# A change to a kernel

A Trainium2 kernel in raw Bass. Each change is traced through the code before it is run; then its result is given, and at the end why.

## The inputs

From the reference program:

~~~python
D_MODEL = 1024
BATCH = 1
SEQ = 128
DEPTH = 2
DEC_BATCH = 1
DEC_SEQ = 512
PAST_LEN = 128
GRID_W = 64
N_EVEN = (DEPTH + 1) // 2
N_ODD = DEPTH // 2
N_ATTN_LAYERS = N_EVEN
N_MOD = 6
EPS = 1e-6
CONV_WIDTH = 512
CONV_KERNEL = 31
N_HEADS = 8
N_KV_HEADS = 2
HEAD_DIM = 64
ATTN_WIDTH = N_HEADS * HEAD_DIM
KV_WIDTH = N_KV_HEADS * HEAD_DIM
Q_BLOCK = 128
ROPE_THETA = 10000.0
FOURIER_GROUPS = 4
FOURIER_GROUP_DIM = 128
FOURIER_WIDTH = FOURIER_GROUPS * FOURIER_GROUP_DIM
SHORT_WIDTH = 512
SHORT_KERNEL = 3
EVEN_IN = 2 * CONV_WIDTH + ATTN_WIDTH + 2 * KV_WIDTH
EVEN_OUT = CONV_WIDTH + ATTN_WIDTH
ODD_IN = FOURIER_WIDTH + 3 * SHORT_WIDTH
ODD_OUT = FOURIER_WIDTH + SHORT_WIDTH
PEER_HEADS = 8
PEER_KEYS = 128
PEER_EXPERTS = PEER_KEYS * PEER_KEYS
PEER_QDIM = 256
PEER_HALF = PEER_QDIM // 2
PEER_TOPK = 16
PEER_TOKEN_BLOCK = 128
kernel_name = 'hybrid_diffusion_prefix_trunk_step'
~~~

The reference program's inputs, by name, type and shape:

~~~text
x_prompt: float32 [1, 128, 1024]
x_sample: float32 [1, 512, 1024]
cache_k: float32 [1, 1, 128, 2, 64]
cache_v: float32 [1, 1, 128, 2, 64]
c: float32 [1, 1024]
c_ctx: float32 [1024]
w_mod: float32 [2, 1024, 6144]
b_mod: float32 [2, 6144]
norm_mix_g: float32 [2, 1024]
norm_ffn_g: float32 [2, 1024]
w_in_even: float32 [1, 1024, 1792]
w_out_even: float32 [1, 1024, 1024]
conv_dw_w: float32 [1, 31, 512]
conv_dw_b: float32 [1, 512]
conv_ln_g: float32 [1, 512]
conv_ln_b: float32 [1, 512]
q_norm_g: float32 [1, 64]
k_norm_g: float32 [1, 64]
w_in_odd: float32 [1, 1024, 2048]
w_out_odd: float32 [1, 1024, 1024]
short_conv_w: float32 [1, 3, 512]
peer_wq: float32 [2, 1024, 2048]
peer_keys: float32 [2, 8, 2, 128, 128]
peer_u: float32 [2, 16384, 1024]
peer_v: float32 [2, 16384, 1024]
final_norm_g: float32 [1024]
~~~

## The kernel

This version passes the check below. Parts that the changes do not touch are left out, as marked.

~~~python
from contextlib import ExitStack
import numpy as np
import concourse.bass as bass
from concourse import mybir
F32 = mybir.dt.float32
U32 = mybir.dt.uint32
ALU = mybir.AluOpType
ACT = mybir.ActivationFunctionType
AX = mybir.AxisListType.X
P = 128
D = 1024
DC = D // P
# ... lines 13 to 15 left out
EXPERTS = KEYS * KEYS
EPS = 1e-6
# ... lines 18 to 23 stand in the diff
LATE = 4
WEIGH = 6
# ... lines 26 to 28 left out
CONVK = 31
CW_ROWS = CONVK + 3
PAD = CONVK // 2
HD = 64
QK = 640
BOX = 1024
BOXES = 2
CTX, SMP = 0, 1
# ... lines 37 to 42 stand in the diff
         (1, SMP): {"start": 12, "norm": 1, "f": 2, "f_end": 4, "cv": 4, "cv_end": 4, "Y": 1, "ff": 1, "out": (1, 2),
# ... lines 44 to 49 stand in the diff
              (2, ("gb", 1)), (5, ("cv", 3)), (7, ("cv", 3)), (3, ("gb", 3)))
ROWS = HEADS * TOPK
# ... lines 52 to 57 left out
def plan_boxes():
    keys = []
    def mod(l, part):
        if part == 0:
            keys.append(("condT", l))
        if l:
# ... lines 64 to 73 stand in the diff
            if g == SMP:
                keys.append(("ckT", g))
# ... lines 76 to 87 left out
        for q, (lo, hi) in enumerate(PARTS[g]):
# ... lines 89 to 117 left out
def plan_weights():
    order = []
# ... lines 120 to 134 stand in the diff
        for q, (lo, hi) in enumerate(PARTS[g]):
            for s in range(4):
# ... lines 137 to 155 stand in the diff
    weights = plan_weights()
    y_prompt, y_sample, new_k, new_v = outs
    with ExitStack() as ctx:
        def sb(name, shape, dt=F32):
            return ctx.enter_context(nc.sbuf_tensor(name, shape, dt))
        def sem(name):
            return ctx.enter_context(nc.semaphore(name))
        def dram(name, shape):
            return nc.dram_tensor(name, shape, F32, kind="Internal").ap()
        modrow = dram("modrow", [2, 2, 6, D])
# ... lines 166 to 169 left out
        ident = sb("ident", [P, P])
        ones = sb("ones", [P, P])
        dft_ch = sb("dft_ch", [P, 2 * P])
        rope = sb("rope", [P, 4, 2, 32])
        iota16 = sb("iota16", [P, 16])
        eye4 = sb("eye4", [P, QUARTER])
        eps = sb("eps", [P, 1])
# ... lines 177 to 186 stand in the diff
        si = sb("si", [P, 2, TOPK], U32)
        sif = sb("sif", [P, 2, TOPK])
# ... lines 189 to 208 left out
        XM = sb("XM", [P, 4, D])
        HT = sb("HT", [P, 4096])
        CAT = sb("CAT", [P, 4096])
        BC = sb("BC", [P, 3, D])
        AR = sb("AR", [P, 7300])
        st = sb("st", [P, 64])
        ps_v = ctx.enter_context(nc.psum_tensor("ps_v", [P, D], F32))
# ... lines 216 to 221 stand in the diff
        vsum_done = sem("vsum_done")
        idx_v_done = sem("idx_v_done")
        w_v_done = sem("w_v_done")
        acc_free = sem("acc_free")
        s_landed = [sem("s_landed0"), sem("s_landed1")]
        topk_done = sem("topk_done")
        negmax_done = sem("negmax_done")
        exp_done = sem("exp_done")
        gelu_done = sem("gelu_done")
        w_done = sem("w_done")
        diag_done = sem("diag_done")
        h_landed = sem("h_landed")
        h_ready = sem("h_ready")
        seg_landed = sem("seg_landed")
        x_new = sem("x_new")
        ss_done = sem("ss_done")
        y_new = sem("y_new")
        x_stored = sem("x_stored")
        fg_landed = sem("fg_landed")
        dve_chain = sem("dve_chain")
# ... lines 242 to 248 stand in the diff
            if name not in named:
                named[name] = sem(name)
            return named[name]
        def wait(eng, s, n, use=""):
            if isinstance(n, int):
                if n > 0:
                    eng.wait_ge(s, n)
            else:
                n.loop.wait(s, n, use)
# ... lines 258 to 307 left out
        def rate(l, g, name, at=None):
# ... lines 309 to 315 left out
        def fill(pe, key):
            box, use = boxes[key]
            if use:
                pe.wait_ge(box_free[box], use)
            return ps_box[box]
        def filled(ins, key):
            ins.then_inc(box_ready[boxes[key][0]], 1)
        def take(eng, key):
            box, use = boxes[key]
            eng.wait_ge(box_ready[box], use + 1)
            return ps_box[box]
        def give(ins, key):
            ins.then_inc(box_free[boxes[key][0]], 1)
# ... lines 329 to 338 stand in the diff
            slot, _, before = weights[key]
            if before is not None and before[0][0] == "wmod":
                sp.wait_ge(S("wmod_read", before[0][1]), before[0][2] + 1)
# ... lines 342 to 349 stand in the diff
            return P * len(BLOCKS[g])
        def ht(g):
            return HT[:, 0:8 * tokens(g)].rearrange("p (c t) -> p c t", c=8)
# ... lines 353 to 380 left out
        gain = CAT[:, 2304:2304 + QK]
        rt1 = CAT[:, 2944:3264]
        rt2 = CAT[:, 3264:3584]
        cw_raw = CAT[0:CW_ROWS, 3584:4096]
# ... lines 385 to 387 left out
        def h_tile(b):
            return CAT[:, (b % 2) * D:(b % 2) * D + D]
        def apart(l, g, q):
            return l == 0 and q == 0
        def h2_tile(l, g, b):
            return CAT[:, D:2 * D] if apart(l, g, 0 if b < PARTS[g][0][1] else 1) else XM[:, b, :]
# ... lines 394 to 400 stand in the diff
            return AR[:, at:at + 4 * P * (hi - lo)].rearrange("p (c t) -> p c t", c=4)
# ... lines 402 to 433 left out
        def mod_at(l, part, what):
            n = P * (MOD_SLICES[part][1] - MOD_SLICES[part][0])
            at = 16 + 2560 * part + {"row": 0, "bias": n, "gain": 2 * n}[what]
# ... lines 437 to 475 stand in the diff
            def mix_in(l, g):
                bc_in(l, g)
                x_in(l, g)
            def bc_in(l, g):
                load_bc(l, g, 1, 0, "bc_in")
                load_bc(l, g, 0, 1, "bc_in")
            def x_in(l, g):
                for b in range(len(BLOCKS[g])):
                    if l == 1:
                        src = xb[BLOCKS[g][b]]
# ... lines 486 to 507 stand in the diff
                        sp.dma_start(v_t[:, 0, :], T["cache_v"][0, 0].rearrange("t v d -> t (v d)")).then_inc(S("cache_in"), 16)
            def kv_out():
# ... lines 510 to 531 stand in the diff
            def prep(l, g, q):
                lo, hi = PARTS[g][q]
# ... lines 534 to 557 left out
            def load_seg(seg, l, g):
                sp.dma_start(x_seg[:, :], xa[index(seg)]).then_inc(seg_landed, 16)
                sp.dma_start(g_seg[:, :], modrow[l, g, 5].partition_broadcast(P)).then_inc(seg_landed, 16)
            def store_seg(seg, l):
                if l == 0:
                    wait(sp, x_new, seg + 1)
                    sp.dma_start(xb[index(seg)], x_seg[:, :]).then_inc(x_stored, 16)
                else:
                    wait(sp, y_new, seg - 4)
                    dst = y_prompt[0] if isinstance(seg, int) and seg == 5 else y_sample[0].rearrange("(b p) d -> b p d", p=P)[index(seg - 6)]
                    sp.dma_start(dst, t_seg[:, :]).then_inc(x_stored, 16)
                wait(sp, x_stored, 16 * (seg + 1))
            def segment(seg, l, g, l_before):
                load_h(seg + 1)
# ... lines 572 to 587 stand in the diff
            even_in(SMP)
            out_in(0, SMP, 0)
# ... lines 590 to 594 left out
            prep_end(0, SMP, 1)
# ... lines 596 to 602 stand in the diff
                mod_out(1, part)
# ... lines 604 to 674 left out
                gather_v(79, 7, k)
# ... lines 676 to 682 stand in the diff
                    seg, r = place
# ... lines 684 to 714 left out
            def cond(l):
                pe.wait_ge(S("cond_in", l), 32)
                box = fill(pe, ("condT", l))
                filled(nc.tensor.transpose(box[:, 0:16], cond_raw, ident[0:16, 0:16]), ("condT", l))
# ... lines 719 to 736 stand in the diff
                box = fill(pe, ("cwT", l, g))
# ... lines 738 to 741 left out
            def turn_h(l, g, name, ready, q=None):
                for b in range(*((0, len(BLOCKS[g])) if q is None else PARTS[g][q])):
                    pe.wait_ge(S(ready, l, g), b + 1)
                    box = fill(pe, (name, l, g, b))
                    src = h_tile(b) if name == "hT" else h2_tile(l, g, b)
                    for c in range(DC):
                        last = nc.tensor.transpose(box[:, c * P:(c + 1) * P], src[:, c * P:(c + 1) * P], ident[:, :])
                    filled(last, (name, l, g, b))
                    rows(rate(l, g, "norm") if q is None else rate(l, g, "norm2", q))
            def proj_t(out, w, col, h):
# ... lines 752 to 758 stand in the diff
                for c in range(4):
                    wv = weight(pe, ("win", 0, g, c // 2))
                    wg = weight(pe, ("win", 0, g, 2 + c // 2))
                    box = fill(pe, ("vg", g, c))
# ... lines 763 to 770 stand in the diff
                    pe.wait_ge(S("cache_dup"), 1)
                    box = fill(pe, ("ckT", g))
# ... lines 773 to 775 left out
                def project(b):
# ... lines 777 to 782 left out
                    filled(last, ("qkv", g, b))
                project(0)
# ... lines 785 to 790 stand in the diff
                    for c in range(4):
                        nc.tensor.transpose(box[:, c * P:(c + 1) * P], rot[:, c * P:(c + 1) * P], ident[:, :])
# ... lines 793 to 795 left out
            def attend(g, b, beside=lambda h: None, cut=lambda h: None):
# ... lines 797 to 842 left out
            def odd_a(g):
# ... lines 844 to 846 left out
                for name, c in ODD_STEPS:
                    box = fill(pe, (name, g, c))
                    first = {"fT": 0, "cv": 4, "gb": 2}[name]
                    last = proj_t(box[:, 0:t], weight(pe, ("win", 1, g, first + c // 2)), (c % 2) * P, h)
                    if name == "cv":
                        last = proj_t(box[:, 512:512 + t], weight(pe, ("win", 1, g, 6 + c // 2)), (c % 2) * P, h)
# ... lines 853 to 858 stand in the diff
                for b in range(nb):
                    box = fill(pe, ("Y", g, b))
# ... lines 861 to 893 left out
            def scores(l, g, q, first=0, end=8):
# ... lines 895 to 897 left out
                for s in range(first, end):
# ... lines 899 to 909 left out
                    for j in range(2):
                        n = 2 * s + j
                        given(pe, ("q", l, g, q, n))
                        box = fill(pe, ("sc", l, g, q, n))
                        for b in range(hi - lo):
# ... lines 915 to 928 stand in the diff
            scores(0, CTX, 0, 0, 2)
# ... lines 930 to 954 left out
                pe.sem_inc(box_ready[boxes[("mod", 1, part)][0]], 1)
                pe.sem_inc(box_free[boxes[("mod", 1, part)][0]], 1)
# ... lines 957 to 993 left out
        def _(act):
            per_seg = {(w_done, "spread"): (8, 0), (diag_done, "spread"): (32, -4), (topk_done, "spread"): (8, 1),
                      (vsum_done, "spread"): (32, -4), (w_done, "gelu"): (8, -2), (w_done, "exps"): (8, -2),
# ... lines 997 to 1003 stand in the diff
                return (dst[QUARTER * e:QUARTER * e + QUARTER].rearrange("p (c q) -> p q c", q=4)[:, q, :],
# ... lines 1005 to 1041 left out
            def rows(n):
                for _ in range(n):
                    seg, r = place
                    place[1] += 1
                    i, h = seg * 8 + r // TOPK, r // TOPK
                    if r % TOPK == LATE and not (isinstance(i, int) and i == 0):
                        late(seg, i, h)
                    if r % TOPK == V_LAG:
                        if not (isinstance(i, int) and i == 0):
                            spread_weights(i - 1)
                        if h == 1 and (seg if isinstance(seg, int) else seg.loop.lo) >= 6:
                            seg_square(seg - 1)
                    if r % TOPK == 12:
                        spread_indices(i, h)
                    if r == ROWS - 1 and not (isinstance(seg, int) and seg == 9):
                        take_h(seg + 1)
# ... lines 1058 to 1075 left out
            def next_segment(h):
                if h == LAST_HEAD:
                    rows(ROWS - place[1])
# ... lines 1079 to 1084 stand in the diff
                dst = cw if l == 0 else cw_odd
                act.wait_ge(S("xm_in", l, g), 16 * len(BLOCKS[g]))
                give(nc.scalar.activation(dst, box[:, 0:4 * rows].rearrange("p (c r) -> p c r", c=4), ACT.Copy), ("cwT", l, g))
            def norm(l, g, name, q=None):
                lo, hi = (0, len(BLOCKS[g])) if q is None else PARTS[g][q]
                at = 0 if name == "hT" else 12
# ... lines 1091 to 1095 left out
                for b in range(lo, hi):
                    if name == "hT" and b >= 2:
                        box, use = boxes[("hT", l, g, b - 2)]
                        act.wait_ge(box_ready[box], use + 1)
                    junk = h_tile(b) if q is None else CAT[:, b * D:(b + 1) * D]
                    chain(nc.scalar.activation(junk, XM[:, b, :], ACT.Square, accum_out=st[:, at + b:at + b + 1]))
                    nc.scalar.activation(st[:, at + 4 + b:at + 5 + b], st[:, at + b:at + b + 1], ACT.Sqrt, bias=eps[:, 0:1],
                                         scale=1.0 / D).then_inc(S("rms", name, l, g), 1)
                    if b > lo:
                        h_sb(l, g, name, b - 1, q)
                        rows(n)
# ... lines 1107 to 1113 stand in the diff
            def even_a(g):
                t = tokens(g)
                for c in range(4):
                    box = take(act, ("vg", g, c))
                    if c >= 2:
                        given(act, ("vg", g, c - 2))
                    nc.scalar.activation(small(c)[:, 0:t], box[:, 512:512 + t], ACT.Sigmoid).then_inc(S("sig", g), 1)
                    rows(rate(0, g, "vg"))
                rows(rate(0, g, "vg_end"))
# ... lines 1123 to 1240 left out
            def third(seg, l, g):
                scores(l, g, 0, 2, 3)
                stored(act, l, g, 0, 2)
                load_s(seg * 8 + 2, 2)
# ... lines 1245 to 1252 stand in the diff
            conv_norm(CTX, 0)
            norm(0, CTX, "h2T", 0)
# ... lines 1255 to 1324 left out
        def _(dve):
# ... lines 1326 to 1328 left out
                      (ss_done, ""): (1, -5), **{(s, ""): (256, 16) for s in u_landed}}
# ... lines 1330 to 1336 stand in the diff
                h, k = r // TOPK, r % TOPK
# ... lines 1338 to 1340 left out
                nc.vector.tensor_tensor_reduce(u_ring[:, k % NU, :], u_ring[:, k % NU, :], h_cur[:, :], 1.0, 0.0,
                                               ALU.mult, ALU.add, act_v[:, h % 2, k:k + 1]).then_inc(dots_done, 1)
            def diagonal(i, c):
# ... lines 1344 to 1347 left out
                nc.vector.tensor_tensor(w_diag[:, c, :, :], w_v[:, 4 * c:4 * c + 4].unsqueeze(2).to_broadcast([P, 4, QUARTER]),
                                        eye4[:, :].unsqueeze(1).to_broadcast([P, 4, QUARTER]), ALU.mult).then_inc(diag_done, 1)
# ... lines 1350 to 1402 left out
            def rows(n):
                for _ in range(n):
                    seg, r = place
                    place[1] += 1
                    dot(seg, r)
                    i, h, static = seg * 8 + r // TOPK, r // TOPK, isinstance(seg, int)
                    if r % TOPK == WEIGH and not (static and i == 0):
                        weigh(i - 1, h - 1)
                    if r % TOPK in DIAG_AT:
                        c = DIAG_AT.index(r % TOPK)
                        of = i - 1 if c < 2 else i - 2
                        if not (static and of < 0):
                            diagonal(of, c)
                    if r == TOPK + V_LAG and not (static and seg == 0):
                        seg_end(seg - 1, int(seg > 5) if static else seg.loop.lo // 5)
                    if r % TOPK == TOPK - 1 and (h < 6 or not (static and seg == 9)):
                        topk(seg + (h + 2) // 8, (h + 2) % 8)
# ... lines 1420 to 1432 left out
            def mod_slice(l, part, s, box):
                first = MOD_SLICES[part][0]
# ... lines 1435 to 1443 stand in the diff
                    dve.wait_ge(S("mod_taken", l), s + 1)
                    for j in range(2):
                        row = mod_at(l, part, "row")[32 * j:32 * j + 2, at:at + P]
                        gain = mod_at(l, part, "gain")[32 * j:32 * j + 2, P * (s % 4):P * (s % 4) + P]
# ... lines 1448 to 1458 stand in the diff
                if q is None:
                    dve.wait_ge(S("bc_in", l, g), 32)
                else:
                    dve.wait_ge(S("bc_ffn", l, g), 32)
                    if not apart(l, g, q):
                        dve.wait_ge(S("xa_out", l, g), 16 * hi)
                for b in range(lo, hi):
                    dve.wait_ge(S("rms", name, l, g), b + 1)
                    r = st[:, at + 8 + b:at + 9 + b]
                    chain(nc.vector.reciprocal(r, st[:, at + 4 + b:at + 5 + b]))
                    dst = h_tile(b) if name == "hT" else h2_tile(l, g, b)
# ... lines 1470 to 1476 stand in the diff
                nc.vector.memset(u[:, :, PAD + t:], 0.0)
                for c in range(4):
                    dve.wait_ge(S("sig", g), c + 1)
# ... lines 1480 to 1485 stand in the diff
            def dup(src, g):
                dst = kdup.rearrange("p (v e d) -> p v e d", v=2, e=2)
                for e in range(2):
                    last = nc.vector.tensor_copy(dst[:, :, e, :], src.rearrange("p (v d) -> p v d", v=2))
# ... lines 1490 to 1495 stand in the diff
                    box, use = boxes[("ckT", g)]
                    dve.wait_ge(box_ready[box], use + 1)
                for b in range(len(BLOCKS[g])):
                    given(dve, ("qkv", g, b))
                    chain(nc.vector.tensor_tensor(nrm, raw[:, 0:QK], raw[:, 0:QK], ALU.mult))
                    nc.vector.tensor_reduce(st[:, 24:34], heads(nrm), AX, ALU.add).then_inc(S("qk_ss", g), 1)
# ... lines 1502 to 1505 left out
                    if b:
                        box, use = boxes[("qkT", g, b - 1)]
                        dve.wait_ge(box_ready[box], use + 1)
# ... lines 1509 to 1521 left out
            def conv(g, q, lo, hi):
                first, end = (P * b for b in PARTS[g][q])
                u, out = conv_u(g), conv_out(g)[:, :, first:end]
                done = 4 * CONVK * q
# ... lines 1526 to 1533 stand in the diff
                        if j == 0:
                            ins = nc.vector.tensor_scalar(out[:, c, :], src, cw[:, c, 0:1], cw[:, c, CONVK:CONVK + 1],
                                                          ALU.mult, ALU.add)
                        else:
                            dve.wait_ge(S("conv", g), done + 4 * j + c - 3)
                            ins = nc.vector.scalar_tensor_tensor(out[:, c, :], src, cw[:, c, j:j + 1], out[:, c, :],
                                                                 ALU.mult, ALU.add)
                        ins.then_inc(S("conv", g), 1)
# ... lines 1542 to 1606 left out
            def mix_out(l, g, q):
                lo, hi = PARTS[g][q]
                dve.wait_ge(S("bc_gate", l, g), 16)
                n = 0
                for s in range(4):
                    for b in range(lo, hi):
# ... lines 1613 to 1619 left out
                        if n < 4 * (hi - lo):
                            chain(last)
# ... lines 1622 to 1632 stand in the diff
            topk(0, 0)
# ... lines 1634 to 1695 left out
_INS = ["x_prompt", "x_sample", "cache_k", "cache_v", "c", "c_ctx", "w_mod", "b_mod", "norm_mix_g", "norm_ffn_g",
# ... lines 1697 to 1704 left out
    out = {"ident": np.eye(P), "dft_ch": np.concatenate([c, s], 1), "iota16": np.tile(np.arange(16.0), (P, 1))}
# ... lines 1706 to 1714 left out
    for part, n, scale in ((0, 2, 1), (1, 4, 2)):
# ... lines 1716 to 1726 left out
    given = {name: _np.ascontiguousarray(inputs[name]) for name in _INS}
# ... lines 1728 to 1735 left out
~~~

## The check

Each version is built for the chip and then run in the instruction-level simulator with its race detector on. The run must end, and the outputs must be finite and agree with the reference within bounds. A version can fail by a data race, a semaphore race, a deadlock, NaN or inf, wrong values, a read of memory that it has not written, or a refusal by the build. The simulator fills memory that was never written with NaN and refuses most reads of bytes that still belong to an earlier tile.

## Change 1, to the kernel above

~~~diff
--- before.py
+++ after.py
@@ -18,6 +18,7 @@
 NU = 8
 NV = 8
 NW = 3
+NWA = 9
 WC = 256
 QUARTER = P // 4
 V_LAG = 8
@@ -37,6 +38,9 @@
 BLOCKS = {CTX: [0], SMP: [1, 2, 3, 4]}
 PARTS = {CTX: ((0, 1),), SMP: ((0, 1), (1, 4))}
 MOD_SLICES = ((0, 8), (8, 24))
+FIRST_ORDER = ([("wmod", s) for s in range(8)] + [("win", 0), ("win", 2), ("wmod", 8), ("win", 1), ("win", 3), ("wmod", 9),
+               ("wmod", 10), ("win", 4), ("win", 5), ("win", 6)] + [("wmod", s) for s in range(11, 24)])
+BESIDE_HEAD = ((13, 14), (15, 16), (17, 18), (19, 20), (21, 22), (23,), (), ())
 RATES = {(0, SMP): {"norm": 1, "vg": 5, "vg_end": 2, "qkv": 5, "attend": (3, 3, 3, 3), "conv_norm": (4, 4), "out": (1, 2),
                     "norm2": (1, 1), "slice": (2, 4)},
          (1, CTX): {"norm": 2, "f": 1, "cv": 2, "Y": 1, "ff": 1, "out": (1,), "norm2": (2,), "slice": (4,)},
@@ -44,6 +48,7 @@
                     "norm2": (1, 1), "slice": (2, 4)}}
 MOD_RATE = 2
 LAST_HEAD = 4
+CTX_EARLY = 14
 ODD_STEPS = (("fT", 0), ("fT", 1), ("cv", 0), ("cv", 1), ("fT", 2), ("fT", 3),
              ("gb", 0), ("gb", 1), ("cv", 2), ("cv", 3), ("gb", 2), ("gb", 3))
 ODD_SLICES = ((0, ("fT", 1)), (4, ("cv", 1)), (6, ("cv", 1)), (1, ("fT", 3)),
@@ -64,10 +69,13 @@
             keys.append(("mod", l, part))
     def mix(l, g):
         nb = len(BLOCKS[g])
-        if (l, g) != (0, SMP):
+        if l == 1:
             keys.append(("cwT", l, g))
         for b in range(nb):
             keys.append(("hT", l, g, b))
+        if (l, g) == (0, CTX):
+            keys.append(("modT",))
+            keys.append(("cwT", l, g))
         if l == 0:
             for c in range(4):
                 keys.append(("vg", g, c))
@@ -120,15 +128,15 @@
     def mod(l, part):
         for s in range(*MOD_SLICES[part]):
             order.append((("wmod", l, s), None, 1))
+    def last_use(s, g):
+        return ("vg", g, 1 if s in (0, 2) else 3) if s < 4 else ("qkv", g, len(BLOCKS[g]) - 1)
     def mix(l, g):
-        nb = len(BLOCKS[g])
-        if l == 0:
-            for s, c in ((0, 1), (2, 1), (1, 3), (3, 3)):
-                order.append((("win", l, g, s), ("vg", g, c), 1))
-            for s in (4, 5, 6):
-                order.append((("win", l, g, s), ("qkv", g, nb - 1), 1))
-            if g == CTX:
-                mod(0, 1)
+        if (l, g) == (0, CTX):
+            for kind, s in FIRST_ORDER:
+                order.append((("wmod", 0, s), None, 1) if kind == "wmod" else (("win", 0, CTX, s), last_use(s, CTX), 1))
+        elif l == 0:
+            for s in (0, 2, 1, 3, 4, 5, 6):
+                order.append((("win", l, g, s), last_use(s, g), 1))
         else:
             for s, (name, c) in ODD_SLICES:
                 order.append((("win", l, g, s), (name, g, c), 1))
@@ -137,19 +145,20 @@
                 order.append((("wout", l, g, q, s), ("out", l, g, s, hi - 1), 1))
             for s in range(8):
                 order.append((("wq", l, g, q, s), ("q", l, g, q, 2 * s + 1), 2))
-    mod(0, 0)
     mix(0, CTX)
     mix(0, SMP)
     mod(1, 0)
     mod(1, 1)
     mix(1, CTX)
     mix(1, SMP)
-    plan, counts = {}, [0] * NW
-    for n, (key, last, dmas) in enumerate(order):
-        slot = n % NW
+    plan, counts, user = {}, [0] * NWA, [None] * NWA
+    early = len(FIRST_ORDER) + 4
+    for n, entry in enumerate(order):
+        key, last, dmas = entry
+        slot = n % NWA if n < early else (n - early) % NW
         counts[slot] += 16 * dmas
-        before = order[n - NW] if n >= NW else None
-        plan[key] = (slot, counts[slot], before)
+        plan[key] = (slot, counts[slot], user[slot])
+        user[slot] = entry
     return plan
 def build(nc, T, outs):
     boxes = plan_boxes()
@@ -177,10 +186,8 @@
         u_ring = sb("u_ring", [P, NU, D])
         v_ring = sb("v_ring", [P, NV, D])
         w_slots = sb("w_slots", [P, NW, DC * WC + 2 * P])
-        h_next = sb("h_next", [P, D])
-        x_seg = sb("x_seg", [P, D])
-        g_seg = sb("g_seg", [P, D])
-        t_seg = sb("t_seg", [P, D])
+        seg_bufs = sb("seg_bufs", [P, 4, D])
+        h_next, x_seg, g_seg, t_seg = (seg_bufs[:, n, :] for n in range(4))
         s_buf = sb("s_buf", [P, 2, 2, KEYS])
         w_diag = sb("w_diag", [P, GROUPS, 4, QUARTER])
         sv = sb("sv", [P, 2, TOPK])
@@ -216,6 +223,7 @@
         ps_box = [ctx.enter_context(nc.psum_tensor(f"ps_box{i}", [P, BOX], F32)) for i in range(BOXES)]
         h_cur = ctx.enter_context(nc.psum_tensor("h_cur", [P, D], F32))
         const_in = sem("const_in")
+        tables_in = sem("tables_in")
         u_landed = [sem(f"u_landed{i}") for i in range(NU)]
         v_landed = [sem(f"v_landed{i}") for i in range(NV)]
         dots_done = sem("dots_done")
@@ -242,7 +250,7 @@
         act_chain = sem("act_chain")
         box_ready = [sem(f"box_ready{i}") for i in range(BOXES)]
         box_free = [sem(f"box_free{i}") for i in range(BOXES)]
-        w_landed = [sem(f"w_landed{i}") for i in range(NW)]
+        w_landed = [sem(f"w_landed{i}") for i in range(NWA)]
         named = {}
         def S(*key):
             name = "_".join(str(k) for k in key)
@@ -329,10 +337,18 @@
         def given(eng, key):
             box, use = boxes[key]
             eng.wait_ge(box_free[box], use + 1)
+        def slot_view(slot):
+            if slot < NW:
+                home = w_slots[:, slot, 0:DC * WC]
+            elif slot < NW + 4:
+                home = v_ring[:, 2 * (slot - NW):2 * (slot - NW) + 2, :].rearrange("p n d -> p (n d)")
+            else:
+                home = seg_bufs[:, 2 * (slot - NW - 4):2 * (slot - NW - 4) + 2, :].rearrange("p n d -> p (n d)")
+            return home.rearrange("p (c n) -> p c n", c=DC)
         def weight(pe, key):
             slot, count, _ = weights[key]
             pe.wait_ge(w_landed[slot], count)
-            return w_slots[:, slot, 0:DC * WC].rearrange("p (c n) -> p c n", c=DC)
+            return slot_view(slot)
         def weight_keys(key):
             return w_slots[:, weights[key][0], DC * WC:DC * WC + 2 * P].rearrange("p (j d) -> p j d", j=2)
         def load_weight(sp, key, src, col, extra=None):
@@ -342,8 +358,7 @@
             elif before is not None:
                 box, use = boxes[before[1]]
                 sp.wait_ge(box_ready[box], use + 1)
-            view = w_slots[:, slot, 0:DC * WC].rearrange("p (c n) -> p c n", c=DC)
-            sp.dma_start(view, src.rearrange("(c p) n -> p c n", p=P)[:, :, col:col + WC]).then_inc(w_landed[slot], 16)
+            sp.dma_start(slot_view(slot), src.rearrange("(c p) n -> p c n", p=P)[:, :, col:col + WC]).then_inc(w_landed[slot], 16)
             if extra is not None:
                 sp.dma_start(weight_keys(key), extra).then_inc(w_landed[slot], 16)
         def tokens(g):
@@ -394,7 +409,8 @@
         def small(b):
             return AR[:, MU_AT + 512 * (b % 2):MU_AT + 512 * (b % 2) + 512]
         def conv_out(g):
-            return HT[:, 0:4 * tokens(g)].rearrange("p (c t) -> p c t", c=4)
+            at = D if g == CTX else 0
+            return HT[:, at:at + 4 * tokens(g)].rearrange("p (c t) -> p c t", c=4)
         def conv_sq(g, q):
             lo, hi = PARTS[g][q]
             at = MU_AT if (g, q) == (SMP, 0) else 0
@@ -437,39 +453,46 @@
             return mod_area(l)[:, at:at + (4 * P if what == "gain" else n)]
         def is_scale(s):
             return s // 4 in (1, 4)
+        mod_t = u_ring[:, 7, 100:132]
+        def mod_bank(l, s, box):
+            if l == 0:
+                box = (ps_v, h_cur)[s // 2 % 2]
+            return box[:, 512 * (s % 2):512 * (s % 2) + P]
+        def mod_rows_in(eng, l, parts):
+            for part in parts:
+                lo, hi = MOD_SLICES[part]
+                bias = T["b_mod"][l, lo * WC:hi * WC].rearrange("(k j n) -> j k n", j=2, n=P)
+                gain = T["norm_ffn_g" if part else "norm_mix_g"][l].rearrange("(k j n) -> j k n", j=2, n=P)
+                for j in range(2):
+                    eng.dma_start(mod_at(l, part, "bias")[32 * j:32 * j + 2, :].rearrange("g (k n) -> g k n", n=P),
+                                 bias[j].partition_broadcast(2)).then_inc(S("mod_in", l, part), 16)
+                    eng.dma_start(mod_at(l, part, "gain")[32 * j:32 * j + 2, :].rearrange("g (k n) -> g k n", n=P),
+                                 gain[j].partition_broadcast(2)).then_inc(S("mod_in", l, part), 16)
         block = ctx.enter_context(nc.Block())
         @block.sync
         def _(sp):
             per_seg = {(h_ready, ""): (1, 1), (x_new, ""): (1, 0), (y_new, ""): (1, -5), (x_stored, ""): (16, 0)}
-            for dst, src in ((ident, "ident"), (dft_ch, "dft_ch"), (iota16, "iota16"), (rope, "rope")):
-                sp.dma_start(dst[:], T[src]).then_inc(const_in, 16)
+            sp.dma_start(ident[:], T["ident"]).then_inc(const_in, 16)
+            def tables_load():
+                for dst, src in ((iota16, "iota16"), (rope, "rope"), (dft_ch, "dft_ch")):
+                    sp.dma_start(dst[:], T[src]).then_inc(tables_in, 16)
             def mod_in(l):
                 sp.dma_start(cond_raw[0:8, :], T["c_ctx"].rearrange("(k p) -> k p", p=P)).then_inc(S("cond_in", l), 16)
                 sp.dma_start(cond_raw[8:16, :], T["c"][0].rearrange("(k p) -> k p", p=P)).then_inc(S("cond_in", l), 16)
-            def mod_rows_in(l, parts):
-                for part in parts:
-                    lo, hi = MOD_SLICES[part]
-                    bias = T["b_mod"][l, lo * WC:hi * WC].rearrange("(k j n) -> j k n", j=2, n=P)
-                    gain = T["norm_ffn_g" if part else "norm_mix_g"][l].rearrange("(k j n) -> j k n", j=2, n=P)
-                    for j in range(2):
-                        sp.dma_start(mod_at(l, part, "bias")[32 * j:32 * j + 2, :].rearrange("g (k n) -> g k n", n=P),
-                                     bias[j].partition_broadcast(2)).then_inc(S("mod_in", l, part), 16)
-                        sp.dma_start(mod_at(l, part, "gain")[32 * j:32 * j + 2, :].rearrange("g (k n) -> g k n", n=P),
-                                     gain[j].partition_broadcast(2)).then_inc(S("mod_in", l, part), 16)
-            def mod(l, part, beside=lambda: None):
+            def mod(l, part):
                 for s in range(*MOD_SLICES[part]):
                     load_weight(sp, ("wmod", l, s), T["w_mod"][l], s * WC)
-                    if s == NW - 1:
-                        beside()
-            def mod_out(l, part, beside=lambda: None):
+            def rows_out(l, part, first, end):
+                for j in range(2):
+                    at = P * 4 * (first - MOD_SLICES[part][0] // 4)
+                    sp.dma_start(modrow[l, :, first:end].rearrange("g m (k j n) -> j g (m k) n", j=2, n=P)[j],
+                                 mod_at(l, part, "row")[32 * j:32 * j + 2, at:at + 4 * P * (end - first)].rearrange("g (k n) -> g k n", n=P)
+                                 ).then_inc(S("mod_out", l), 16)
+            def mod_out(l, part):
                 lo, hi = MOD_SLICES[part]
                 sp.wait_ge(S("mod_taken", l), hi)
                 sp.wait_ge(S("mod_row", l), 4 * (part + 1))
-                for j in range(2):
-                    sp.dma_start(modrow[l, :, lo // 4:hi // 4].rearrange("g m (k j n) -> j g (m k) n", j=2, n=P)[j],
-                                 mod_at(l, part, "row")[32 * j:32 * j + 2, :].rearrange("g (k n) -> g k n", n=P)
-                                 ).then_inc(S("mod_out", l), 16)
-                beside()
+                rows_out(l, part, lo // 4, hi // 4)
                 sp.wait_ge(S("mod_out", l), 32 * (part + 1))
             def load_bc(l, g, m, slot, name):
                 sp.dma_start(BC[:, slot, :], modrow[l, g, m].partition_broadcast(P)).then_inc(S(name, l, g), 16)
@@ -486,22 +509,12 @@
                     else:
                         src = T["x_prompt" if g == CTX else "x_sample"][0, b * P:(b + 1) * P, :]
                     sp.dma_start(XM[:, b, :], src).then_inc(S("xm_in", l, g), 16)
-                if l == 0 and g == SMP:
-                    return
-                if l == 0:
-                    sp.dma_start(cw_raw[0:CONVK, :], T["conv_dw_w"][0]).then_inc(S("cw_in", l, g), 16)
-                    for j, name in enumerate(("conv_dw_b", "conv_ln_g", "conv_ln_b")):
-                        sp.dma_start(cw_raw[CONVK + j:CONVK + j + 1, :], T[name]).then_inc(S("cw_in", l, g), 16)
-                    for h in range(10):
-                        sp.dma_start(gain[:, HD * h:HD * (h + 1)],
-                                     T["q_norm_g" if h < 8 else "k_norm_g"][0].partition_broadcast(P)).then_inc(S("gain_in", g), 16)
-                else:
+                if l == 1:
                     sp.dma_start(cw_raw[0:3, :], T["short_conv_w"][0]).then_inc(S("cw_in", l, g), 16)
-            def even_in(g, first=0, end=7):
-                w = T["w_in_even"][0]
-                for s in (0, 2, 1, 3, 4, 5, 6)[first:end]:
-                    load_weight(sp, ("win", 0, g, s), w, s * WC)
-                    if s == 3 and g == SMP:
+            def even_in(g):
+                for s in (0, 2, 1, 3, 4, 5, 6):
+                    load_weight(sp, ("win", 0, g, s), T["w_in_even"][0], s * WC)
+                    if s == 3:
                         box, use = boxes[("hT", 0, g, 3)]
                         sp.wait_ge(box_ready[box], use + 1)
                         sp.dma_start(raw[:, 512:640], T["cache_k"][0, 0].rearrange("t v d -> t (v d)")).then_inc(S("cache_in"), 16)
@@ -510,22 +523,25 @@
                 sp.wait_ge(S("rot", CTX), 1)
                 sp.dma_start(new_k[0, 0].rearrange("t v d -> t (v d)"), rot[:, 512:640]).then_inc(S("kv_out"), 16)
                 sp.dma_start(new_v[0, 0].rearrange("t v d -> t (v d)"), v_t[:, 0, :]).then_inc(S("kv_out"), 16)
-                sp.wait_ge(S("kv_out"), 32)
             def odd_in(g):
                 for s, _ in ODD_SLICES:
                     load_weight(sp, ("win", 1, g, s), T["w_in_odd"][0], s * WC)
                 box, use = boxes[("gb", g, 3)]
                 sp.wait_ge(box_ready[box], use + 1)
                 sp.dma_start(dft_t(g), T["dft_ctx" if g == CTX else "dft_smp"]).then_inc(S("dft_in", g), 16)
+            def wout_in(l, g, q):
+                for s in range(4):
+                    load_weight(sp, ("wout", l, g, q, s), T["w_out_even" if l == 0 else "w_out_odd"][0], s * WC)
             def out_in(l, g, q):
-                lo, hi = PARTS[g][q]
                 if q == 0:
                     sp.wait_ge(S("h_tok", l, g), len(BLOCKS[g]))
                     load_bc(l, g, 2, 2, "bc_gate")
                     load_bc(l, g, 4, 0, "bc_ffn")
                     load_bc(l, g, 3, 1, "bc_ffn")
-                for s in range(4):
-                    load_weight(sp, ("wout", l, g, q, s), T["w_out_even" if l == 0 else "w_out_odd"][0], s * WC)
+                wout_in(l, g, q)
+                out_end(l, g, q)
+            def out_end(l, g, q):
+                lo, hi = PARTS[g][q]
                 sp.wait_ge(S("x_mixed", l, g), q + 1)
                 for b in range(lo, hi):
                     sp.dma_start(xa[seg_of(l, g, b)], XM[:, b, :]).then_inc(S("xa_out", l, g), 16)
@@ -572,16 +588,31 @@
                 store_seg(seg - 1, l_before)
                 load_seg(seg, l, g)
             mod_in(0)
-            mod(0, 0, lambda: mod_rows_in(0, (0, 1)))
-            x_in(0, CTX)
-            even_in(CTX, 0, 2)
-            mod_out(0, 0, lambda: even_in(CTX, 2, 3))
-            bc_in(0, CTX)
-            even_in(CTX, 3)
-            mod(0, 1)
-            kv_out()
-            mod_out(0, 1)
-            out_in(0, CTX, 0)
+            for n, (kind, s) in enumerate(FIRST_ORDER):
+                if kind == "wmod":
+                    load_weight(sp, ("wmod", 0, s), T["w_mod"][0], s * WC)
+                else:
+                    load_weight(sp, ("win", 0, CTX, s), T["w_in_even"][0], s * WC)
+                if (kind, s) == ("wmod", 2):
+                    x_in(0, CTX)
+                elif (kind, s) == ("wmod", 7):
+                    tables_load()
+                elif (kind, s) == ("wmod", 20):
+                    kv_out()
+                    sp.wait_ge(S("mod_taken", 0), 12)
+                    rows_out(0, 1, 2, 3)
+            sp.wait_ge(S("mod_out", 0), 32)
+            load_bc(0, CTX, 2, 2, "bc_gate")
+            wout_in(0, CTX, 0)
+            sp.wait_ge(S("mod_taken", 0), 24)
+            sp.wait_ge(S("mod_row", 0), 8)
+            rows_out(0, 1, 3, 6)
+            rows_out(0, 0, 0, 2)
+            sp.wait_ge(S("kv_out"), 32)
+            sp.wait_ge(S("mod_out", 0), 96)
+            load_bc(0, CTX, 4, 0, "bc_ffn")
+            load_bc(0, CTX, 3, 1, "bc_ffn")
+            out_end(0, CTX, 0)
             prep(0, CTX, 0)
             mix_in(0, SMP)
             prep_end(0, CTX, 0)
@@ -596,7 +627,7 @@
             store_seg(1, 0)
             load_seg(2, 0, SMP)
             mod_in(1)
-            mod_rows_in(1, (0, 1))
+            mod_rows_in(sp, 1, (0, 1))
             for part in range(2):
                 mod(1, part)
             for part in range(2):
@@ -676,7 +707,7 @@
         @block.tensor
         def _(pe):
             per_seg = {(acc_free, ""): (1, 0), (diag_done, ""): (32, -5), **{(s, ""): (256, -32) for s in v_landed}}
-            pe.wait_ge(const_in, 64)
+            pe.wait_ge(const_in, 16)
             place = [0, 0]
             def rows(n):
                 for _ in range(n):
@@ -719,18 +750,30 @@
                 given(pe, ("condT", l))
             def mod_slices(l, box, lo, hi):
                 ct = cond_t(l).rearrange("p (g c) -> p c g", g=2)
+                ahead = 4 if l == 0 else 2
                 for s in range(lo, hi):
-                    if s >= 2:
-                        pe.wait_ge(S("mod_taken", l), s - 1)
-                    at = 512 * (s % 2)
+                    if s >= ahead:
+                        pe.wait_ge(S("mod_taken", l), s + 1 - ahead)
+                    out = mod_bank(l, s, box)
                     w = weight(pe, ("wmod", l, s))
                     for c in range(DC):
                         for j in range(2):
-                            last = nc.tensor.matmul(box[32 * j:32 * j + 2, at:at + P], ct[:, c, :], w[:, c, j * P:(j + 1) * P],
+                            last = nc.tensor.matmul(out[32 * j:32 * j + 2, :], ct[:, c, :], w[:, c, j * P:(j + 1) * P],
                                                     start=(c == 0), stop=(c == DC - 1))
                     last.then_inc(S("wmod_read", l), 1)
                     if l:
                         rows(MOD_RATE)
+            def mod_turn():
+                pe.wait_ge(S("mod_taken", 0), 8)
+                pe.wait_ge(S("mod_row", 0), 4)
+                box = fill(pe, ("modT",))
+                for m in range(2):
+                    for c in range(DC):
+                        s, j = 4 * m + c // 2, c % 2
+                        row = mod_at(0, 0, "row")[32 * j:32 * j + 2, P * s:P * s + P]
+                        last = nc.tensor.transpose(box[:, 16 * m + 2 * c:16 * m + 2 * c + 2], row,
+                                                   ident[32 * j:32 * j + 2, 32 * j:32 * j + 2])
+                filled(last, ("modT",))
             def cw_turn(l, g):
                 rows = CW_ROWS if l == 0 else 3
                 pe.wait_ge(S("cw_in", l, g), 16 * (4 if l == 0 else 1))
@@ -752,7 +795,7 @@
                 for c in range(DC):
                     last = nc.tensor.matmul(out, w[:, c, col:col + P], h[:, c, :], start=(c == 0), stop=(c == DC - 1))
                 return last
-            def even_a(g):
+            def even_a(g, beside=lambda c: None):
                 t, nb = tokens(g), len(BLOCKS[g])
                 h = ht(g)
                 given(pe, ("hT", 0, g, nb - 1))
@@ -763,8 +806,9 @@
                     proj_t(box[:, 512:512 + t], wg, (c % 2) * P, h)
                     filled(proj_t(box[:, 0:t], wv, (c % 2) * P, h), ("vg", g, c))
                     rows(rate(0, g, "vg"))
+                    beside(c)
                 rows(rate(0, g, "vg_end"))
-            def even_qkv(g):
+            def even_qkv(g, beside=lambda: None):
                 nb = len(BLOCKS[g])
                 h = ht(g)
                 if g == SMP:
@@ -785,6 +829,7 @@
                 for b in range(nb):
                     if b + 1 < nb:
                         project(b + 1)
+                    beside()
                     rows(rate(0, g, "qkv"))
                     pe.wait_ge(S("rot", g), b + 1)
                     box = fill(pe, ("qkT", g, b))
@@ -853,6 +898,7 @@
                     filled(last, (name, g, c))
                     odd_rows(g, name, c)
             def odd_fft(g):
+                pe.wait_ge(tables_in, 48)
                 t, nb = tokens(g), len(BLOCKS[g])
                 f, y = f_t(g), y_tok(g)
                 given(pe, ("fT", g, 3))
@@ -915,14 +961,18 @@
                             last = nc.tensor.matmul(box[:, b * P:(b + 1) * P], q_sb(g, q, j)[:, b * P:(b + 1) * P],
                                                     ky_sb(g, q)[:, j, :], start=True, stop=True)
                         filled(last, ("sc", l, g, q, n))
+            def slices(which):
+                for s in which:
+                    mod_slices(0, None, s, s + 1)
             cond(0)
-            mod_slices(0, ps_v, *MOD_SLICES[0])
+            slices(range(6))
+            turn_h(0, CTX, "hT", "h_tok")
+            slices((6, 7))
+            mod_turn()
             cw_turn(0, CTX)
-            turn_h(0, CTX, "hT", "h_tok")
-            even_a(CTX)
-            even_qkv(CTX)
-            lo, hi = MOD_SLICES[1]
-            attend(CTX, 0, lambda h: mod_slices(0, ps_v, lo + 2 * h, lo + 2 * h + 2))
+            even_a(CTX, lambda c: slices(((), (8,), (), (9, 10))[c]))
+            even_qkv(CTX, lambda: slices((11, 12)))
+            attend(CTX, 0, lambda h: slices(BESIDE_HEAD[h]))
             conv_norm(CTX, 0)
             mix_out(0, CTX, 0)
             turn_h(0, CTX, "h2T", "h2_tok", 0)
@@ -997,7 +1047,8 @@
                       (dots_done, ""): (128, 0), (dots_done, "h"): (128, 128), (negmax_done, ""): (8, 2), (topk_done, ""): (8, 1),
                       (h_landed, ""): (16, 32), (x_new, ""): (1, 0)}
             chain = Chain(act, act_chain)
-            act.wait_ge(const_in, 64)
+            mod_rows_in(act, 0, (0, 1))
+            act.wait_ge(const_in, 16)
             act.wait_ge(S("ones_set"), 1)
             place = [0, 0]
             def by_quarter(dst, src, e, q):
@@ -1079,6 +1130,13 @@
                     start(1)
             def cond(l):
                 give(nc.scalar.activation(cond_t(l), take(act, ("condT", l))[:, 0:16], ACT.Silu), ("condT", l))
+            def small_in():
+                act.dma_start(cw_raw[0:CONVK, :], T["conv_dw_w"][0]).then_inc(S("cw_in", 0, CTX), 16)
+                for j, name in enumerate(("conv_dw_b", "conv_ln_g", "conv_ln_b")):
+                    act.dma_start(cw_raw[CONVK + j:CONVK + j + 1, :], T[name]).then_inc(S("cw_in", 0, CTX), 16)
+                for h in range(10):
+                    act.dma_start(gain[:, HD * h:HD * (h + 1)],
+                                  T["q_norm_g" if h < 8 else "k_norm_g"][0].partition_broadcast(P)).then_inc(S("gain_in", CTX), 16)
             def cw_sb(l, g):
                 rows = CW_ROWS if l == 0 else 3
                 box = take(act, ("cwT", l, g))
@@ -1107,7 +1165,16 @@
                 h_sb(l, g, name, hi - 1, q)
                 rows(n)
             def h_sb(l, g, name, b, q):
+                if (l, g, name) == (0, CTX, "hT"):
+                    give(nc.scalar.activation(mod_t, take(act, ("modT",))[:, 0:32], ACT.Copy), ("modT",))
+                    given(act, ("modT",))
                 box = take(act, (name, l, g, b))
+                if (l, g, name) == (0, CTX, "hT"):
+                    for c in range(DC):
+                        last = nc.scalar.activation(ht(g)[:, c, :], box[:, c * P:(c + 1) * P], ACT.Identity,
+                                                    scale=mod_t[:, 16 + 2 * c:17 + 2 * c], bias=mod_t[:, 2 * c:2 * c + 1])
+                    give(last, (name, l, g, b))
+                    return
                 dst, at = (ht(g), b * P) if q is None else (h2_t(g, q), (b - PARTS[g][q][0]) * P)
                 give(nc.scalar.activation(dst[:, :, at:at + P], box[:, :].rearrange("p (c t) -> p c t", c=8), ACT.Copy),
                      (name, l, g, b))
@@ -1245,8 +1312,9 @@
                 scores(l, g, 0, 3, 4)
                 stored(act, l, g, 0, 3)
             cond(0)
+            small_in()
+            norm(0, CTX, "hT")
             cw_sb(0, CTX)
-            norm(0, CTX, "hT")
             even_a(CTX)
             even_qkv(CTX)
             attend(CTX, 0)
@@ -1330,7 +1398,7 @@
             chain = Chain(dve, dve_chain)
             nc.vector.memset(eps[:, :], EPS)
             nc.vector.memset(ones[:, :], 1.0 / 512).then_inc(S("ones_set"), 1)
-            dve.wait_ge(const_in, 64)
+            dve.wait_ge(const_in, 16)
             chain(nc.vector.tensor_reduce(eye4[:, :], ident[:, :].rearrange("p (e m) -> p m e", e=4), AX, ALU.add))
             place = [0, 0]
             def dot(seg, r):
@@ -1435,9 +1503,10 @@
                 dve.wait_ge(S("mod_in", l, part), 16 * 4)
                 dve.wait_ge(S("wmod_read", l), s + 1)
                 at = P * (s - first)
+                src = mod_bank(l, s, box)
                 for j in range(2):
                     row = mod_at(l, part, "row")[32 * j:32 * j + 2, at:at + P]
-                    ins = nc.vector.tensor_tensor(row, box[32 * j:32 * j + 2, 512 * (s % 2):512 * (s % 2) + P],
+                    ins = nc.vector.tensor_tensor(row, src[32 * j:32 * j + 2, :],
                                                   mod_at(l, part, "bias")[32 * j:32 * j + 2, at:at + P], ALU.add)
                 ins.then_inc(S("mod_taken", l), 1)
                 if is_scale(s):
@@ -1448,11 +1517,17 @@
                         ins = nc.vector.scalar_tensor_tensor(row, row, 1.0, gain, ALU.add, ALU.mult)
                     ins.then_inc(S("mod_row", l), 1)
             def mod(l, part):
-                box = ps_v if l == 0 else ps_box[boxes[("mod", l, part)][0]]
+                box = ps_box[boxes[("mod", l, part)][0]]
                 for s in range(*MOD_SLICES[part]):
-                    if l:
-                        rows(MOD_RATE)
+                    rows(MOD_RATE)
                     mod_slice(l, part, s, box)
+            def slices(which):
+                for s in which:
+                    mod_slice(0, int(s >= MOD_SLICES[1][0]), s, None)
+            def unit_rows():
+                dve.wait_ge(S("rms", "hT", 0, CTX), 1)
+                chain(nc.vector.reciprocal(st[:, 8:9], st[:, 4:5]))
+                nc.vector.tensor_scalar(h_tile(0), XM[:, 0, :], st[:, 8:9], None, ALU.mult).then_inc(S("h_tok", 0, CTX), 1)
             def norm(l, g, name, q=None):
                 lo, hi = (0, len(BLOCKS[g])) if q is None else PARTS[g][q]
                 at = 0 if name == "hT" else 12
@@ -1470,7 +1545,7 @@
                     chain(nc.vector.scalar_tensor_tensor(dst, XM[:, b, :], r, BC[:, 0, :], ALU.mult, ALU.mult))
                     nc.vector.tensor_tensor(dst, dst, BC[:, 1, :], ALU.add).then_inc(S("h_tok" if name == "hT" else "h2_tok", l, g), 1)
                     rows(rate(l, g, "norm") if q is None else rate(l, g, "norm2", q))
-            def even_a(g):
+            def even_a(g, beside=lambda c: None):
                 t = tokens(g)
                 u = conv_u(g)
                 nc.vector.memset(u[:, :, 0:PAD], 0.0)
@@ -1480,6 +1555,7 @@
                     box = take(dve, ("vg", g, c))
                     give(nc.vector.tensor_tensor(u[:, c, PAD:PAD + t], box[:, 0:t], small(c)[:, 0:t], ALU.mult), ("vg", g, c))
                     rows(rate(0, g, "vg"))
+                    beside(c)
                 rows(rate(0, g, "vg_end"))
             def heads(ap, n=10):
                 return ap.rearrange("p (h d) -> p h d", h=n)
@@ -1490,6 +1566,7 @@
                 return last
             def even_qkv(g):
                 dve.wait_ge(S("gain_in", CTX), 160)
+                dve.wait_ge(tables_in, 48)
                 if g == SMP:
                     dve.wait_ge(S("cache_in"), 32)
                     dup(raw[:, 512:640], g).then_inc(S("cache_dup"), 1)
@@ -1526,8 +1603,9 @@
                 if lo == 0 and q == 0:
                     given(dve, ("vg", g, 3))
                     given(dve, ("cwT", 0, CTX))
-                    box, use = boxes[("qkv", g, len(BLOCKS[g]) - 1)]
-                    dve.wait_ge(box_ready[box], use + 1)
+                    if g == SMP:
+                        box, use = boxes[("qkv", g, len(BLOCKS[g]) - 1)]
+                        dve.wait_ge(box_ready[box], use + 1)
                 for j in range(lo, hi):
                     for c in range(4):
                         src = u[:, c, first + j:end + j]
@@ -1622,11 +1700,14 @@
                             rows(rate(l, g, "out", q))
                 last.then_inc(S("x_mixed", l, g), 1)
                 rows(rate(l, g, "out", q))
-            mod(0, 0)
-            norm(0, CTX, "hT")
-            even_a(CTX)
+            slices(range(5))
+            unit_rows()
+            slices((5, 6, 7))
+            even_a(CTX, lambda c: slices(((), (8,), (), (9, 10))[c]))
+            conv(CTX, 0, 0, CTX_EARLY)
             even_qkv(CTX)
-            attend(CTX, 0, 0, (0, CONVK), lambda h: [mod_slice(0, 1, MOD_SLICES[1][0] + 2 * h + j, ps_v) for j in range(2)])
+            slices((11, 12))
+            attend(CTX, 0, 0, (CTX_EARLY, CONVK), lambda h: slices(BESIDE_HEAD[h]))
             conv_norm(CTX, 0)
             mix_out(0, CTX, 0)
             norm(0, CTX, "h2T", 0)
~~~

### Trace

1. The hunks in order.
- `NWA = 9`, `FIRST_ORDER`, `BESIDE_HEAD`, `CTX_EARLY = 14`: constants.
- `plan_boxes`: for (0, CTX) the order becomes hT, new `modT`, `cwT`.
- `plan_weights`: the first 35 loads use nine slots, later loads three; `before` is the slot's last user.
- `seg_bufs` replaces four tiles; new `tables_in`; nine `w_landed`.
- `slot_view`: slots 3 to 6 in `v_ring`, 7 and 8 in `seg_bufs`.
- `conv_out(CTX)` moves to `HT[:, 1024:1536]`.
- `mod_t` in `u_ring`; `mod_bank` over `ps_v` and `h_cur`; `mod_rows_in` takes an engine.
- SP: `const_in` covers `ident` only; `rows_out`; small loads leave `x_in`; `kv_out` loses its wait; new opening; `bc_in(0, CTX)` removed.
- PE: `ahead = 4`, `mod_turn`, `beside` hooks, `tables_in` wait in `odd_fft`.
- ACT: `mod_rows_in`, `small_in`, scaled evacuation in `h_sb`.
- DVE: `unit_rows`, `slices`, early `conv`, `tables_in` wait.

2. Weight slots. `FIRST_ORDER` has 8 + 10 + 13 = 31 entries, so `early` = 35 includes the four `wout` of CTX. Entries n=0..7 are wmod 0..7, n=8 win0 (slot 8), n=9 win2 (slot 0, waits `wmod_read` ≥ 1), n=10 wmod8, n=11 win1, n=12 win3, n=13, 14 wmod 9, 10, n=15 win4, n=16 win5, n=17 win6 (slot 8, waits box vg1). n=18 wmod11 waits vg1, n=20 and 21 wait vg3, n=24..26 wait qkv0, n=27 wmod20 waits `wmod_read` ≥ 12, n=30 wmod23 waits ≥ 15. Can SP wait on PE work that needs a later load? PE needs win0, win2 for c=0, wmod8 after c=1, win1, win3 for c=2, wmod 9, 10 after c=3, win4..6 for `project(0)`, then 11, 12: every wait names work fed by an earlier n. No cycle. From n=35, slot 0 has user wmod20, slot 1 wmod21, slot 2 wmod22, so `wq` with its keys stays in `w_slots`.

3. The stop after wmod20. SP waits `rot` ≥ 1 and `mod_taken` ≥ 12. DVE order is `even_qkv(CTX)` then `slices((11, 12))`; PE issues slices 11, 12 before `pe.wait_ge(S("rot", g), b + 1)`, needing `mod_taken` ≥ 8 and 9, given in `even_a`. Both waits are met with loads up to n=19. `rows_out(0, 1, 2, 3)` reads row columns 0:512, slices 8..11; `is_scale` is false for 8 // 4 = 2, so `mod_taken` ≥ 12 covers the last write.

4. `mod_out` counts. The first `rows_out` gives 32, waited at once before `load_bc(0, CTX, 2, 2, "bc_gate")`. Two more give 96, waited whole. `mod_row` reaches 4 after slices 4..7 and 8 after 16..19. SMP's `bc_in` reads `modrow` rows 0, 1 after the 96 wait. The gate load lost `h_tok` ≥ 1, but BC slot 2 has no earlier printed user.

5. PSUM banks of the slices. s=0: `ps_v` 0:128, s=1: `ps_v` 512:640, s=2, 3: `h_cur`, s=4: `ps_v` again after `mod_taken` ≥ 1; s=23 reuses the bank of s=19 after ≥ 20. The increment sits on the j=1 read only, as in the passing lines with a distance of two; the distance now matches four banks. The first main-loop write of `h_cur` lies in left-out lines.

6. Boxes. The key order is condT, hT, modT, cwT, vg0. PE fills hT after slice 5, modT after slice 7, then cwT. ACT takes modT, gives it, takes hT, gives it, then `cw_sb`. If boxes alternate over two, condT and modT share one, hT and cwT the other: `fill(modT)` waits for condT's give, `fill(cwT)` for hT's give, which needs only modT filled. No cycle. The assignment lines are left out.

7. `unit_rows`. DVE's slices 0..4 need PE's, which need no DVE work past slice 0. `rms` follows ACT's Square, whose junk output is `h_tile(0)`; the chain, Sqrt and `rms` order that write before DVE's. The Square reads `XM[:, 0, :]`. The printed `xm_in` wait is in `cw_sb`, which now runs after `norm(0, CTX, "hT")`. Does `norm` wait itself? Lines 1091 to 1095 are left out; `cw_sb` is skipped for (0, SMP), so a separate wait must serve that group, but whether it serves CTX cannot be read. Left open.

8. `mod_turn` operands. `s, j = 4 * m + c // 2, c % 2`; input `row[32j:32j+2, ...]`, identity `ident[32j:32j+2, 32j:32j+2]`, output `box[:, 16m+2c : 16m+2c+2]`. Data side: `mod_taken` ≥ 8 and `mod_row` ≥ 4 cover all eight slices. Column 16m+2c+g is model columns 128c.. of shift (m=0) or scale (m=1), g=0 being CTX; ACT reads `16 + 2c` as scale and `2c` as bias, which agrees. `given(act, ("modT",))` orders the copy into `mod_t` before its pointer use.

9. Do the sixteen transposes conflict in PSUM? All write fp32 columns 0..31 of one box, 128 bytes, so one bank, on all 128 partitions. Their operands start at partition 0 for even c and partition 32 for odd c, with two rows each. The Trainium skill, "TensorE: Matmul & The Clock Gate", states that the row tile follows the operands' start partition and that matmuls in different row groups run concurrently. So c=0 is row tile 0, c=1 row tile 32, back to back. The Trainium skill, "PSUM — Partial Sum Buffer", states that different row tiles may not write one bank at the same time, that software must synchronise them, and that sums came out silently wrong at one or two columns. Between the transposes there is no wait or increment: only `filled(last, ("modT",))` after the loop. By contrast the slice matmuls vary the output partition (column tiles, different quadrants), which that page allows. This is an unordered pair of writes to one bank and quadrant, on every schedule.

10. Remaining places. `conv(CTX, 0, 0, 14)` writes `HT[:, 1024:1536]` while PE reads `ht(CTX)` = 0:1024, so dropping the qkv wait is harmless for those bytes; the second call resumes at j=14 with count 4·14 + c − 3. `small_in` writes `cw_raw` at CAT 3584:4096 and `gain` at 2304:2944, clear of `h_tile(0)`; counts 64 and 160 match their waits. `iota16` and `rope` are read on DVE after the `tables_in` wait. The handover of `v_ring`, `seg_bufs` and `u_ring[:, 7]` to gathers and segment loads is in left-out lines. SBUF total is unchanged.

11. Weighing. No deadlock or semaphore miscount appears in the printed lines. Step 9 is certain whenever `mod_turn` runs, early in the kernel; the open `XM` read of step 7, if real, is also a data race and earlier. The builder might refuse the row-tile pattern first, but no printed rule says so, and a simulator might overlook it. The forecast is a data race through a PSUM bank conflict in `mod_turn`.

Verdict before the run: it fails with a data race (chance of passing: 30 in 100).

### Result

The version failed with a data race.

~~~text
PsumBankConflict: PSUM bank conflict (core 0): PE WRITE(ps_box0) and the earlier PE WRITE(ps_box0) both use PSUM bank 2, partitions 0-31, and nothing orders them: the earlier instruction is PE instruction #138 and engine PE is only synchronized with PE instructions through #137. PSUM collision: two Tensor Engine matmuls from different row tiles (stationary operands at SBUF partitions 0 and 32, tiling mode 32x128) write the same PSUM bank quadrant (partitions 0-127 and 0-127) without ordering. The PE array runs different row tiles of one tiling mode concurrently; on trn2 this is NRT error 1004 (PSUM_COLLISION) at 4 or more fp32 columns per matmul and silently wrong sums at 1-2 columns.
Prior Instruction I-8697 :  PE Matmult wait:S[box_free0]>=1 out=[dt.float32@ps_box0_set:[[1024, 128], [1, 2]]] in=[dt.float32@ident_set:[[128, 2], [1, 2]], dt.float32@u_ring_set+16:[[8192, 2], [1, 128]]] start_tensor_calc=True stop_tensor_calc=True is_transpose=True tile_size=(32, 128) tile_position=(0, 0) 
Current Instruction I-8698 :  PE Matmult out=[dt.float32@ps_box0_set+2:[[1024, 128], [1, 2]]] in=[dt.float32@ident_set+4128:[[128, 2], [1, 2]], dt.float32@u_ring_set+262160:[[8192, 2], [1, 128]]] start_tensor_calc=True stop_tensor_calc=True is_transpose=True tile_size=(32, 128) tile_position=(32, 0) 
~~~

## Trying a fix

Step 9 found it: the c=0 and c=1 transposes of `mod_turn` (I-8697, I-8698), row tiles (0, 0) and (32, 0), both write bank 2 of `ps_box0`. A repair must separate them; giving each `j` its own 512-column bank needs no wait between transposes.

~~~diff
--- before.py
+++ after.py
@@ -772,5 +772,6 @@
                         s, j = 4 * m + c // 2, c % 2
                         row = mod_at(0, 0, "row")[32 * j:32 * j + 2, P * s:P * s + P]
-                        last = nc.tensor.transpose(box[:, 16 * m + 2 * c:16 * m + 2 * c + 2], row,
+                        at = 512 * j + 8 * m + 2 * (c // 2)
+                        last = nc.tensor.transpose(box[:, at:at + 2], row,
                                                    ident[32 * j:32 * j + 2, 32 * j:32 * j + 2])
                 filled(last, ("modT",))
@@ -1167,11 +1168,13 @@
             def h_sb(l, g, name, b, q):
                 if (l, g, name) == (0, CTX, "hT"):
-                    give(nc.scalar.activation(mod_t, take(act, ("modT",))[:, 0:32], ACT.Copy), ("modT",))
+                    turned = take(act, ("modT",))[:, :].rearrange("p (j n) -> p j n", j=2)[:, :, 0:16]
+                    give(nc.scalar.activation(mod_t.rearrange("p (j n) -> p j n", j=2), turned, ACT.Copy), ("modT",))
                     given(act, ("modT",))
                 box = take(act, (name, l, g, b))
                 if (l, g, name) == (0, CTX, "hT"):
                     for c in range(DC):
+                        at = 16 * (c % 2) + 2 * (c // 2)
                         last = nc.scalar.activation(ht(g)[:, c, :], box[:, c * P:(c + 1) * P], ACT.Identity,
-                                                    scale=mod_t[:, 16 + 2 * c:17 + 2 * c], bias=mod_t[:, 2 * c:2 * c + 1])
+                                                    scale=mod_t[:, at + 8:at + 9], bias=mod_t[:, at:at + 1])
                     give(last, (name, l, g, b))
                     return
~~~

Row tile 0 now writes only the first bank of the box and row tile 32 only the second; columns 0 to 15 of each are all written, and the copy and pointer reads use the same layout. The one increment on the last transpose must cover both row tiles, which in-order completion supports. The larger risk is a fault hidden behind this one, likely in the handover of `v_ring`, `seg_bufs` or `u_ring` in left-out lines. Chance of passing: 68 in 100.

The patched version passed the check.

The run confirms that the bank conflict is gone and that none shows behind it in the simulator; the patched version was not run on a chip. The patch cures the fault: the outputs of the two row tiles now lie in different banks, with no wait added and no part of the change given up. The risk named for `v_ring`, `seg_bufs` and `u_ring` did not show. The printed lines show no second place to mend.

## Why change 1 failed

The deciding rule is in the message and in the Trainium skill, "PSUM — Partial Sum Buffer": different row tiles may not write one bank at the same time, and software must keep them apart. These outputs have two columns, so a chip would likely be harmed too (not run). Before the change `mod_turn` did not exist: shift and scale reached DVE through `modrow` and `BC`, and `turn_h` used operands on all 128 partitions.

The trace in hindsight. The forecast was right. Step 9 decided it by the true cause, naming the c=0 and c=1 pair that the message reports.

One detail of step 3 is off: `mod_taken` ≥ 8 is given by DVE's `slices((5, 6, 7))`, before `even_a`, and only ≥ 9 is given inside it; its conclusion stands.

The doubts of step 11 are settled: the build accepted the pattern and the simulator caught it. Step 6 could only suppose that boxes alternate, because the assignment lines are left out; `ps_box0` and `wait:S[box_free0]>=1` fit that. Step 7's open `XM` read, and the handovers that steps 5 and 10 left to unprinted lines, are not altered by the patch, and the patched version passed the simulator's check.

To carry over. When a change adds back-to-back PE transposes or matmuls whose operands start at different 32-partition offsets, compute the PSUM bank and quadrants of each output. Where different row tiles of one tiling mode would write the same bank and quadrant, put the outputs in different banks or place a semaphore between the writes; disjoint columns of one bank are not enough.
